# A change to a kernel

A Trainium2 kernel in raw Bass. Each change is traced through the code before it is run; then its result is given, and at the end why.

## The inputs

From the reference program:

~~~python
D_MODEL = 1024
BATCH = 1
SEQ = 256
DEPTH = 1
D_FF = 2816
RMS_EPS = 1e-6
N_DIR = 2
D_HYENA = 512
HYENA_ORDER = 2
HYENA_BANDS = 16
HYENA_EMB = 2 * HYENA_BANDS + 1
HYENA_FFN = 64
HYENA_MIN_DECAY = abs(math.log(1e-2)) / 1.5
HYENA_MAX_DECAY = abs(math.log(1e-2)) / 0.3
FILTER_EPS = 1e-6
D_RWKV = 512
RWKV_HEAD = 64
RWKV_HEADS = D_RWKV // RWKV_HEAD
DECAY_LORA = 64
AAA_LORA = 64
GATE_LORA = 160
GN_EPS = 64e-5
N_HY_IN = 3 * D_HYENA
N_RW_IN = 3 * D_RWKV + N_DIR * (DECAY_LORA + AAA_LORA) + GATE_LORA
N_GATE = 2 * D_MODEL
N_IN = N_HY_IN + N_RW_IN + N_GATE
MEM_LEN = 256
SB_HEADS = 16
SB_HEAD_DIM = 64
SB_WIDTH = SB_HEADS * SB_HEAD_DIM
SB_BLOCK = 128
SSM_EXPAND = 2
SSM_INNER = SSM_EXPAND * D_MODEL
SSM_HEAD_DIM = 64
SSM_HEADS = SSM_INNER // SSM_HEAD_DIM
SSM_GROUPS = 4
SSM_STATE = 128
SSM_CONV = 4
SSM_CHUNK = 128
SSM_CONV_DIM = SSM_INNER + 2 * SSM_GROUPS * SSM_STATE
XA_HEADS = 4
XA_HEAD_DIM = D_MODEL // XA_HEADS
_drawn_inputs = setup_inputs
def setup_inputs(seed=0):
    out = dict(first_inputs(seed))
    for name, value in second_inputs(seed + 1).items():
        if name != "x":
            out[name + "_2"] = value
    return out
def setup_inputs(seed=0):
    import zlib
    import numpy as np
    out = dict(_drawn_inputs(seed))
    spreads = {}
    factors = {'rw_w2': 2.896,
     'rw_k_k': 4.417,
     'rw_k_a': 2.758,
     'rw_ln_w': 3.828,
     'rw_ln_b': 8.0,
     'conv_b_2': 6.218,
     'g_ssm_norm_2': 4.191,
     'g_post_mix_2': 3.531,
     'g_pre_xa_2': 4.541,
     'g_mem_2': 3.031,
     'g_post_xa_2': 11.116,
     'g_pre_ffn_2': 10.798,
     'g_post_ffn_2': 22.275}
    for name, (base, spread) in spreads.items():
        noise = np.random.default_rng([zlib.crc32(name.encode()), seed]).standard_normal(out[name].shape)
        drawn = base * np.exp(spread * noise) if base else spread * noise
        out[name] = __import__('jax').numpy.asarray(drawn.astype(out[name].dtype))
    for name, factor in factors.items():
        out[name] = (out[name] * factor).astype(out[name].dtype)
    return out
~~~

## The kernel

This version passes the check below. Parts that the changes do not touch are left out, as marked.

~~~python
import math
from contextlib import ExitStack
import numpy as np
import concourse.bass as bass
from concourse import mybir
F32 = mybir.dt.float32
F32R = mybir.dt.float32r
ALU = mybir.AluOpType
ACT = mybir.ActivationFunctionType
AX = mybir.AxisListType
P = 128
T = 256
TB = T // P
D = 1024
KD = D // P
# ... lines 16 to 22 left out
CH = 32
# ... lines 24 to 26 left out
RING = 4
# ... lines 28 to 68 left out
PARAMS = {}
_n = 0
for _name, _cols in [
    ("ffn1_norm", KD), ("mix_norm", KD), ("ffn2_norm", KD), ("final_norm", KD), ("g_pre_mix", KD),
# ... lines 73 to 77 left out
]:
    PARAMS[_name] = (_n, _cols)
    _n += _cols
NPARAMS = _n
TABLES = {}
_n = 0
for _name, _cols in [
    ("ident", P), ("ones", P), ("head_ones", P), ("upper", 2 * P), ("level_n", P), ("level_t", 5 * P),
# ... lines 86 to 92 left out
def tables():
# ... lines 94 to 96 left out
    t["ones"] = np.ones((P, P))
# ... lines 98 to 107 left out
    before = (i[:, None] < i[None]).astype(float)
    t["causal"] = np.concatenate([before, np.ones((P, P)), before], 1)
# ... lines 110 to 125 left out
    tt = pos / np.float32(T - 1)
# ... lines 127 to 134 left out
    for name, (at, cols) in TABLES.items():
        out[:, at:at + cols] = t[name]
# ... lines 137 to 139 left out
        self.index, self.engine, self.order = {}, [], []
# ... lines 141 to 250 left out
def build_program(nc, w, params_in, tables_in, x_in, mem_in, lora_in, filt_in, decay_in, out):
    jobs = plan_jobs()
    counts = {}
    with ExitStack() as ctx:
        sems = {}
        def S(name):
            if name not in sems:
                sems[name] = ctx.enter_context(nc.semaphore(name))
                counts[name] = 0
            return sems[name]
# ... lines 261 to 274 left out
        ctx.enter_context(nc.sbuf_tensor("below_split", [P, words - base_words - split_words], F32))
        act_parts = ctx.enter_context(nc.sbuf_tensor("act_parts", [P, 2 * KF * T], F32R))
        h_parts = ctx.enter_context(nc.sbuf_tensor("h_parts", [P, 2 * KD * T], F32R))
        ring_parts = ctx.enter_context(nc.sbuf_tensor("ring_parts", [P, 2 * RING * KD * P], F32R))
        ACT_HI, ACT_LO = (act_parts[:, i * KF * T:(i + 1) * KF * T].rearrange("p (a b) -> p a b", a=KF) for i in range(2))
        H_HI, H_LO = (h_parts[:, i * KD * T:(i + 1) * KD * T].rearrange("p (a b) -> p a b", a=KD) for i in range(2))
        W_HI, W_LO = (ring_parts[:, i * RING * KD * P:(i + 1) * RING * KD * P]
                      .rearrange("p (a b c) -> p a b c", a=RING, b=KD) for i in range(2))
        top = [0]
        def cut(cols, *shape):
            if top[0] < base_words:
                assert top[0] + cols <= base_words
                a = base[:, top[0]:top[0] + cols]
            else:
                a = stages[:, top[0] - base_words:top[0] - base_words + cols]
            top[0] += cols
            assert top[0] <= words, top[0]
            if len(shape) == 2:
                a = a.rearrange("p (a b) -> p a b", a=shape[0], b=shape[1])
            if len(shape) == 3:
                a = a.rearrange("p (a b c) -> p a b c", a=shape[0], b=shape[1], c=shape[2])
            if len(shape) == 4:
                a = a.rearrange("p (a b c d) -> p a b c d", a=shape[0], b=shape[1], c=shape[2], d=shape[3])
            return a
        par = cut(NPARAMS)
        tab_split = TABLES["dft"][0]
        tab = cut(tab_split)
        x = cut(KD * T, KD, T)
        h = cut(KD * T, KD, T)
        ring = cut(RING * KD * P, RING, KD, P)
        root = cut(T)
        rs = cut(T)
        lora = cut(4 * HY, 4, HY)
        gate_tmp = cut(2 * T, 2, T)
        rs2 = gate_tmp[:, 0]
        c_mid = cut(28)
        c_fb = cut(2)
        c_ka = cut(4)
        c_a = cut(1)
        eps = cut(1)
        one_col = cut(1)
        gain_sq = cut(KD)
        assert base_words - top[0] in (0, 1)
        top[0] = free_from = base_words
        act_raw = cut(KF * T, KF, T)[:, 0:2]
        sq = cut(KD * T, KD, T)
        sq2 = sq.rearrange("p (a b) c -> p a (b c)", a=4)
        x2 = x.rearrange("p (a b) c -> p a (b c)", a=4)
        def param(name, i=0, rows=P):
            at, cols = PARAMS[name]
            assert i < cols
            return par[0:rows, at + i:at + i + 1]
        def table(name, rows=P):
            at, cols = TABLES[name]
            return tab[0:rows, at:at + cols]
        ident, ones, head_ones = table("ident"), table("ones"), table("head_ones")
        upper = table("upper").rearrange("p (a b) -> p a b", a=2)
        level_t = table("level_t").rearrange("p (a b) -> p a b", a=5)
        gates_dram = nc.dram_tensor("gates_dram", (P, 8, 2 * T), F32, kind="Internal").ap()
        psum = ctx.enter_context(nc.psum_tensor("psum", [P, 8, 512], F32))
        LP = [psum[:, i, :] for i in range(2)]
        MB = [psum[:, 2 + i, :] for i in range(BANKS)]
        ACC = [psum[:, 2 + i, :] for i in range(4)]
        GB = psum[:, 7, :]
        GATE_BANK = [GB, LP[0], LP[1], GB, LP[0], LP[1], GB, LP[0]]
        SS2 = psum[:, 7, T:2 * T]
        SS = psum[:, 7, 0:T]
        top[0] = free_from
        U = cut(28 * T, 28, T)
        G = cut(KH * T, KH, T)
        KK = cut(KH * T, KH, T)
        BON = cut(KH * T, KH, T)
        Y = cut(KH * T, KH, T)
        rwkv_from = top[0]
        L = cut(KH * T, KH, T)
        A = cut(KH * T, KH, T)
        AR = cut(2 * KH * T, KH, TB, 2, P)
        BE = cut(KH * T, KH, T)
        KA = cut(KH * T, KH, T)
        hat_from = top[0]
        BH = cut(KH * T, KH, T)
        KHAT = cut(KH * T, KH, T)
        hat_to = top[0]
        TM = {n: cut(TB * HY, TB, HY) for n in ("v", "alpha", "beta", "kappa")}
        BX = cut(4 * 4 * 2 * P, 4, 4, 2, P)
        KX = cut(4 * 4 * 2 * P, 4, 4, 2, P)
        WT = cut(KH * T, KH, T)
        AV = cut(TB * HY, TB, HY)
        EEND = cut(KH * NCH)
        tr_from = top[0]
        RV = cut(KH * T, KH, T)
        C = BE
        EP, EX, EN = C, KA, BH
        top[0] = tr_from
        TN = cut(4 * HY, 4, 4, P)
        TT = cut(4 * HY, 4, 4, P)
        rwkv_top = top[0]
        top[0] = hat_from
        BT = cut(2 * HY, 2, 4, P)
        PR = cut(2 * HY, 2, 4, P)
        assert top[0] <= hat_to
        top[0] = tr_from
        HS = cut((NCH + 1) * KH * 64, NCH + 1, KH * 64)
        SA = cut(TB * HY, TB, 2, HY // 2)
        assert top[0] <= rwkv_top
        top[0] = rwkv_from
        FK = cut(2 * NFREQ * HY, ORDERS, NFREQ, HY)
        FKP = cut(2 * HY, ORDERS, HY)
        sin_in = cut(T)
        sin_k = cut(T)
        sin_out = cut(2 * T, 2, T)
        assert top[0] == hat_from
        late_tab = cut(TB * 2 * T + NFREQ * T + T)
        dft = late_tab[:, 0:TB * 2 * T].rearrange("p (a b) -> p a b", a=TB)
        idft = late_tab[:, TB * 2 * T:TB * 2 * T + NFREQ * T].rearrange("p (a b) -> p a b", a=NFREQ)
        feats = late_tab[:, TB * 2 * T + NFREQ * T:]
        filt_w = cut(2 * 64 + 4 * HY)
        spectra_from = top[0]
        fsum = cut(2 * 2 * HY, ORDERS, TB, HY)
        fdiff = cut(2 * 2 * HY, ORDERS, TB, HY)
        fnorm = cut(2 * HY, ORDERS, HY)
        env_from = top[0]
        env = cut(4 * 2 * HY, TB, 4, HY)
        decay_row = cut(4 * HY, 4, HY)
        top[0] = env_from
        ZF = cut(4 * HY, 4, HY)
        Z1, Z2 = BON, KK
        top[0] = spectra_from
        ZT = cut(TB * HY, TB, HY)
        YF = cut(NFREQ * HY, NFREQ, HY)
# ... lines 405 to 452 left out
        def tell(ins, name, n=1):
            ins.then_inc(S(name), n)
            counts[name] += n
            return counts[name]
# ... lines 457 to 477 left out
        def over(a, n):
            return a.unsqueeze(1).broadcast_to([a.shape[0], n, a.shape[1]])
        def along(a, n):
            return a.unsqueeze(2).broadcast_to([a.shape[0], a.shape[1], n])
        NORMS = ["ffn1_norm", "mix_norm", "ffn2_norm", "final_norm", "g_pre_mix", "g_mem", "g_post_mix",
                 "g_pre_xa", "g_post_xa", "g_pre_ffn", "g_post_ffn"]
        X_VERSION = {"mix_norm": 1, "ffn2_norm": 2, "final_norm": 3, "g_pre_mix": 4, "g_pre_xa": 5, "g_pre_ffn": 6}
# ... lines 485 to 500 left out
        def split_tiles(eng, make, first, end):
            loops = (end - first) // RING
            if loops > 1:
                with eng.Fori(0, loops) as it:
                    for i in range(RING):
                        make(eng, first + i, it)
            else:
                loops = 0
            for n in range(first + RING * loops, end):
                make(eng, n)
        block = ctx.enter_context(nc.Block())
        @block.sync
        def _(sp):
            w_tile = [w[n] for n in range(RING)]
            for s in range(RING):
                sp.dma_start(ring[:, s].rearrange("p a b -> p (a b)"), w_tile[s]).then_inc(landed[s], 16)
            def refill(m, split, it=None):
                slot = m % RING
                if split:
                    value = SPLIT_RANK[m] + 1
                    sp.wait_ge(S("low_ready"), value if it is None else RING * it + value)
                else:
                    sp.wait_ge(S("tile_used"), m + 1 if it is None else RING * it + (m + 1))
                n = m + RING
                sp.dma_start(flat(ring[:, slot]), w[n] if it is None else w[RING * it + n]).then_inc(landed[slot], 16)
            for first, end, split in RUNS:
                end = min(end, TILES - RING)
                loops = (end - first) // RING
                if loops > 1:
                    with sp.Fori(0, loops) as it:
                        for i in range(RING):
                            refill(first + i, split, it)
                else:
                    loops = 0
                for m in range(first + RING * loops, end):
                    refill(m, split)
        @block.tensor
        def _(pe):
            begun = [0]
            accs = [0]
            blocks_split = [0]
            def mm(o, l, r, start=True, stop=True, loose=False):
                return pe.matmul(o, l, r, start=start, stop=stop, skip_group_check=loose)
            def begin(name):
                i = jobs.index[name]
                assert i == begun[0], (name, i, begun)
                begun[0] += 1
                if i >= BANKS:
                    wait_emptied(pe, jobs.order[i - BANKS][0])
                return MB[i % BANKS]
            def banks_idle():
                for name, engine, _ in reversed(jobs.order[:begun[0]][-BANKS:]):
                    wait_emptied(pe, name)
                if accs[0]:
                    pe.wait_ge(S("acc_read"), accs[0])
            def done(ins):
                tell(ins, "job_done")
            def wait_tile(n, it=None):
                value = 16 * (n // RING + 1)
                pe.wait_ge(landed[n % RING], value if it is None else 16 * it + value)
                return ring[:, n % RING]
            def norm_sum(i):
# ... lines 563 to 573 stand in the diff
                return mm(o, l_lo, r_hi, start=False, stop=stop, loose=loose)
            def wait_parts(n, it=None):
                value = SPLIT_RANK[n] + 1
                pe.wait_ge(S("low_ready"), value if it is None else RING * it + value)
                return W_HI[:, n % RING], W_LO[:, n % RING]
            def pair(name, j, rhs, it=None, parts_of=None, parts=(H_HI, H_LO)):
                g = FIRST_PAIR[name] + j
                if g >= 2:
                    engine, before = PAIR_OWNER[g - 2]
                    pe.wait_ge(S(engine + "_freed_pair"), before + 1 if it is None else before + 1 + 2 * it)
                for half in range(2):
                    if 2 * j + half >= COUNT[name]:
                        break
                    n = START[name] + 2 * j + half
                    dst = LP[g % 2][:, half * T:half * T + T]
                    if name in SPLIT:
                        hi, lo = wait_parts(n, it)
                        for k in range(KD):
                            if parts_of is not None and half == 0:
                                pe.wait_ge(S("h_low"), KD * parts_of + k + 1)
                            m = mm3(dst, hi[:, k], lo[:, k], parts[0][:, k], parts[1][:, k], k == 0, k == KD - 1)
                    else:
                        tile = wait_tile(n, it)
                        for k in range(KD):
                            m = mm(dst, tile[:, k], rhs[:, k], start=k == 0, stop=k == KD - 1)
                    m.then_inc(S("tile_used"), 1)
            def ups(name, rhs, version):
                if name not in SPLIT:
                    pe.wait_ge(S("h_ready"), KD * version)
                pairs = PAIRS[name]
                for j in range(min(2, pairs)):
                    pair(name, j, rhs, None, SPLIT_VERSION[version] if name in SPLIT and j == 0 else None)
                loops = (pairs - 2) // 2
                if COUNT[name] % 2:
                    loops = 0
                if loops > 1:
                    with pe.Fori(0, loops) as it:
                        pair(name, 2, rhs, it)
                        pair(name, 3, rhs, it)
                else:
                    loops = 0
                for j in range(2 + 2 * loops, pairs):
                    pair(name, j, rhs)
            def acc_tile(n, rhs, first, last, it=None):
                tile = wait_tile(n, it)
                for m_ in range(KD):
                    m = mm(ACC[m_ // 2][:, (m_ % 2) * T:(m_ % 2) * T + T], tile[:, m_], rhs,
                           start=first and m_ % 2 == 0, stop=last, loose=True)
                m.then_inc(S("tile_used"), 1)
            def downs(name, rhs):
                banks_idle()
                if name in SPLIT:
                    for k in range(COUNT[name]):
                        hi, lo = wait_parts(START[name] + k)
                        slot = blocks_split[0] % KD
                        blocks_split[0] += 1
                        pe.wait_ge(S("block_low"), blocks_split[0])
                        for m_ in range(KD):
                            m = mm3(ACC[m_ // 2][:, (m_ % 2) * T:(m_ % 2) * T + T], hi[:, m_], lo[:, m_],
                                    H_HI[:, slot], H_LO[:, slot], k == 0 and m_ % 2 == 0,
                                    k == COUNT[name] - 1, loose=True)
                        m.then_inc(S("tile_used"), 1)
# ... lines 636 to 640 left out
            def ffn_down(name, index):
                banks_idle()
                n0 = START[name]
                def one(k, it=None):
# ... lines 645 to 647 left out
                    at = k if it is None else RING * it + k
                    for m_ in range(KD):
                        m = mm3(ACC[m_ // 2][:, (m_ % 2) * T:(m_ % 2) * T + T], hi[:, m_], lo[:, m_],
                                ACT_HI[:, at], ACT_LO[:, at], it is None and k == 0 and m_ % 2 == 0,
                                it is None and k == KF - 1, loose=True)
# ... lines 653 to 661 left out
            def by_token(name, src, parts=(H_HI, H_LO), after_tile=None):
                banks_idle()
                for k in range(COUNT[name]):
# ... lines 665 to 668 left out
                    for b in range(TB):
                        at = slice(b * P, b * P + P)
                        for half in range(2):
                            cols = slice(half * HY, half * HY + HY)
                            if name in SPLIT:
                                m = mm3(ACC[2 * b + half], parts[0][:, k, at], parts[1][:, k, at], hi[:, cols], lo[:, cols],
                                        k == 0, k == COUNT[name] - 1, loose=True)
                            else:
                                m = mm(ACC[2 * b + half], src[:, k, at], tile[:, cols],
                                       start=k == 0, stop=k == COUNT[name] - 1, loose=True)
# ... lines 679 to 689 left out
            def fill(what, limit):
# ... lines 691 to 711 left out
                for k in range(4 * (i % 2), 4 * (i % 2) + 4):
                    m = mm(bank[:, half * T:half * T + T], tile[:, k], h[:, k], start=k == 0, stop=k == KD - 1, loose=True)
# ... lines 714 to 748 left out
            for d in range(2):
# ... lines 750 to 825 left out
                for c in range(NCH):
                    b, r = c // 4, slice(CH * (c % 4), CH * (c % 4) + CH)
                    if c % 4 == 0:
# ... lines 829 to 832 left out
                        for e in range(2):
                            for q in range(KH):
                                hd = 2 * q + e
                                u, hh = 2 * b + hd // 4, hd % 4
                                m = mm(o2[e][:, q * 64:q * 64 + 64], TT[:, u, hh], AV[:, b, hd * 64:hd * 64 + 64],
                                       start=q == 0, stop=c == 0, loose=True)
                    if c:
                        fill("hyena", 12 * d + 4 * (1 + c // 3))
                        pe.wait_ge(S("state_ready"), 7 * d + c)
                        for e in range(2):
                            er = slice(64 * e, 64 * e + 64)
                            for q in range(KH):
                                m = mm(o2[e][r, q * 64:q * 64 + 64], WT[er, q, c * CH:c * CH + CH],
                                       HS[er, c, q * 64:q * 64 + 64], start=False, stop=True, loose=True)
# ... lines 847 to 852 left out
                    for hd in range(8):
                        q, e = hd // 2, slice(64 * (hd % 2), 64 * (hd % 2) + 64)
                        mm(LP[c % 2][e, q * 64:q * 64 + 64], TM["kappa"][r, b, hd * 64:hd * 64 + 64],
                           TM["v"][r, b, hd * 64:hd * 64 + 64], start=hd < 2, stop=False, loose=True)
                    fill("hyena", 12 * d + 4 * (1 + c // 3))
                    pe.wait_ge(S("sa_ready"), 8 * d + c + 1)
                    for hd in range(8):
                        q, e = hd // 2, slice(64 * (hd % 2), 64 * (hd % 2) + 64)
                        m = mm(LP[c % 2][e, q * 64:q * 64 + 64], TM["beta"][r, b, hd * 64:hd * 64 + 64],
                               SA[r, b, hd % 2, q * 64:q * 64 + 64], start=False, stop=True, loose=True)
# ... lines 863 to 866 left out
                for pr in range(2):
                    o = begin(("y", d, pr))
                    for qq in range(2):
                        q = 2 * pr + qq
                        for e in range(2):
                            er = slice(64 * e, 64 * e + 64)
                            hd = 2 * q + e
                            for b in range(TB):
                                u, hh = 2 * b + hd // 4, hd % 4
                                cols = slice(qq * T + b * P, qq * T + b * P + P)
                                mm(o[er, cols], SA[:, b, e, q * 64:q * 64 + 64], BX[:, u, hh, 1],
                                   start=qq == 0 and b == 0, stop=False, loose=True)
                                m = mm(o[er, cols], TM["v"][:, b, hd * 64:hd * 64 + 64], KX[:, u, hh, 1],
                                       start=False, stop=True, loose=True)
                                for cc in range(4):
                                    if 4 * b + cc == 0:
                                        continue
                                    at = qq * T + b * P + cc * CH
                                    m = mm(o[er, at:at + CH], HS[er, 4 * b + cc, q * 64:q * 64 + 64],
                                           AR[er, q, b, 1, cc * CH:cc * CH + CH], start=False, stop=True, loose=True)
# ... lines 887 to 917 left out
            for o_ in range(ORDERS):
                pe.wait_ge(S("filt_sq"), 4 * (o_ + 1))
                o = begin(("filter_norm", o_))
                for i in range(4):
                    m = mm(o, ones, ZSQ[:, o_, i], start=i == 0, stop=i == 3)
# ... lines 923 to 976 left out
            def scores_into(o, i, start, stop):
                q, r = i // 2, slice(64 * (i % 2), 64 * (i % 2) + 64)
                mm(o[:, 0:T], K2[r, q, 0:P], Q[r, q, :], start=start, stop=stop, loose=True)
                return mm(o[:, T:T + P], K2[r, q, P:T], Q[r, q, P:T], start=False, stop=stop, loose=True)
            for n in range(8 + 2):
# ... lines 982 to 985 left out
                for hd in (2 * n - 2, 2 * n - 1):
                    if 1 <= n < 9:
# ... lines 988 to 991 left out
                        mm(o[:, 0:T], table("tri"), lm[:, 0:T], start=False, stop=False, loose=True)
                        mm(o[:, P:T], ones, lm[:, T:T + P], start=False, stop=True, loose=True)
                        done(mm(o[:, T:T + P], table("tri"), lm[:, T:T + P], start=False, stop=True, loose=True))
                if n >= 2:
                    q = n - 2
                    o = begin(("attend", q))
                    for e in range(2):
# ... lines 999 to 1002 left out
                        mm(o[r, 0:T], V2[:, 0, hd * 64:hd * 64 + 64], wa[:, 0:T], start=True, stop=False, loose=True)
                        m = mm(o[r, P:T], V2[:, 1, hd * 64:hd * 64 + 64], wa[:, T:T + P], start=False, stop=True, loose=True)
# ... lines 1005 to 1016 left out
            for g0 in range(0, 4, 2):
                o = begin(("cb", g0))
                for gg in range(2):
                    for b in range(TB):
                        at = (gg * TB + b) * P
                        m = mm(o[:, at:at + P], XBC[:, 16 + g0 + gg, b * P:b * P + P], XBC[:, 20 + g0 + gg, b * P:b * P + P])
# ... lines 1023 to 1034 left out
            def decay_rows(t):
                g, b, half = TURN[t]
                o = begin(("decay_rows", t))
                for i in range(4):
                    hd = 8 * g + 4 * half + i
                    m = mm(o[:, i * P:i * P + P], ident[0:32, hd:hd + 1].broadcast_to([32, P]),
                           dtf[0:32, 2, b * P:b * P + P])
                done(m)
            def ssm_y(t):
# ... lines 1044 to 1049 left out
                for i in range(4):
                    hd = 8 * g + 4 * half + i
                    dst = o[64 * (i % 2):64 * (i % 2) + 64, (i // 2) * P:(i // 2) * P + P]
                    m = mm(dst, XTM[:, b, hd * 64:hd * 64 + 64], DM[:, t % 2, i],
                           start=i < 2, stop=b == 0, loose=True)
                    if b:
                        m = mm(dst, S0[:, g, (4 * half + i) * 64:(4 * half + i) * 64 + 64], CE[:, t % 2, i],
                               start=False, stop=True, loose=True)
# ... lines 1058 to 1067 left out
            for g0 in range(0, 4, 2):
                o = begin(("group_norm", g0))
                for gg in range(2):
                    pe.wait_ge(S("gy_sq"), g0 + gg + 1)
                    for q in range(4):
                        m = mm(o[:, gg * T:gg * T + T], ones, SQ4[:, 4 * (g0 + gg) + q], start=q == 0, stop=q == 3)
# ... lines 1074 to 1120 left out
        def _(a):
            def f(o, i, func, **kw):
                return a.activation(o, i, func, **kw)
            def root_of(i):
# ... lines 1125 to 1127 left out
                tell(f(root, SS, ACT.Sqrt, scale=1.0 / D, bias=eps[:, 0:1]), "root_ready")
# ... lines 1129 to 1160 left out
            def silus(name, version):
                n0, fp = START[name], FIRST_PAIR[name]
                before = PAIR_OWNER[fp][1]
                def one(j, it=None):
# ... lines 1165 to 1170 left out
                    f(gate_tmp[:, j % 2], LP[(fp + j) % 2][:, 0:T], ACT.Silu).then_inc(S("silu_ready"), 1)
# ... lines 1172 to 1196 left out
            a.dma_start(par, params_in).then_inc(S("in_par"), 16)
# ... lines 1198 to 1208 left out
            def taps_mid(p, it):
                bank = LP[(FIRST_PAIR["conv_in"] + p) % 2]
                at = PARAMS["tap_bias"][0]
                for half in range(2):
                    blk = 4 * it + (2 * p + half)
                    ins = f(U[:, blk], bank[:, half * T:half * T + T], ACT.Identity, scale=c_mid[:, bass.ds(blk, 1)],
                            bias=par[:, bass.ds(blk + at, 1)])
# ... lines 1216 to 1346 left out
            a.wait_ge(S("second_sum"), 1)
            tell(f(root, rs2, ACT.Sqrt, bias=eps[:, 0:1]), "root_ready")
            split_h(4)
            def conv_last(p, it):
                bank = LP[(FIRST_PAIR["xbc"] + p) % 2]
                at, bt = PARAMS["conv_w"][0] + 72, PARAMS["conv_b"][0]
                for half in range(2):
                    blk = 4 * it + (2 * p + half)
                    ins = f(XBC[:, blk], bank[:, half * T:half * T + T], ACT.Identity,
                            scale=par[:, bass.ds(blk + at, 1)], bias=par[:, bass.ds(blk + bt, 1)])
# ... lines 1357 to 1359 left out
            for at, scale in ((0, 0.125), (4, 1.0)):
                with a.Fori(0, 2) as it:
                    for p in range(2):
                        ahead("qk", at + p, it)
                        a.wait_ge(S("tile_used"), START["qk"] + 2 * (at + p) + 2 + 4 * it)
                        f(G2[:, 2 * it + (at + p)], LP[(FIRST_PAIR["qk"] + p) % 2], ACT.Copy, scale=scale)\
# ... lines 1366 to 1371 left out
            def z_silu(p, it):
                bank = LP[(FIRST_PAIR["z"] + p) % 2]
# ... lines 1374 to 1416 left out
            for t in range(TURNS):
                if t + 1 < TURNS:
                    exps(t + 1)
                if t % 2:
                    j = t // 2
                    a.wait_ge(S("tile_used"), START["gates2"] + 2 * j + 2)
                    f(G2[:, j], LP[(FIRST_PAIR["gates2"] + j) % 2], ACT.Sigmoid).then_inc(S("act_freed_pair"), 1)
# ... lines 1424 to 1439 left out
            def mem_keys(name, j, to):
                a.wait_ge(S("tile_used"), START[name] + 2 * j + 2)
                f(KM2[:, to], LP[(FIRST_PAIR[name] + j) % 2], ACT.Copy).then_inc(S("act_freed_pair"), 1)
# ... lines 1443 to 1466 left out
            def xa_queries(p, it):
                bank = LP[(FIRST_PAIR["xq"] + p) % 2]
# ... lines 1469 to 1497 left out
        def _(v):
            def tt(o, i, j, op):
                return v.tensor_tensor(o, i, j, op)
# ... lines 1501 to 1505 left out
            def step(ins):
                link(v, ins, "dve_step")
# ... lines 1508 to 1532 left out
                    if split and k >= 2:
                        low_of_h(k - 2)
                if split:
                    low_of_h(KD - 2)
                    low_of_h(KD - 1)
            def residual(name, scale):
                v.wait_ge(S("tile_used"), tiles_done(name))
                for c in range(4):
                    tell(stt(x2[:, c], ACC[c], scale, x2[:, c], MUL, ADD), "x_ready")
                v.wait_ge(S("x_ready"), counts["x_ready"])
                signal("acc_read")
            def post_norm(i):
                inverse_root(i)
                for c in range(4):
                    for k in (2 * c, 2 * c + 1):
                        ins = stt(h[:, k], ACC[c][:, (k % 2) * T:(k % 2) * T + T], param(NORMS[i], k), rs, MUL, MUL)
                        if k < KD - 1:
                            step(ins)
                    if c == 3:
                        tell(ins, "acc_read")
                        v.wait_ge(S("acc_read"), counts["acc_read"])
                    tell(tt(x2[:, c], x2[:, c], flat(h[:, 2 * c:2 * c + 2]), ADD), "x_ready")
            def ffn_mul(name, index):
                n0, fp = START[name], FIRST_PAIR[name]
                def low_of_act(j, it=None):
                    value = KF * index + j + 1
                    v.wait_ge(S("act_high"), value if it is None else value + 2 * it)
                    at = j if it is None else 2 * it + j
                    tt(ACT_LO[:, at], act_raw[:, j % 2], ACT_HI[:, at].bitcast(F32), SUB).then_inc(S("act_low"), 1)
                def one(j, it=None):
                    for n in (n0 + 2 * j + 2, n0 + 2 * j + 3):
                        make_low(v, n, it)
                    value = KF * index + j + 1
                    v.wait_ge(S("silu_ready"), value if it is None else value + 2 * it)
                    if j >= 2:
                        v.wait_ge(S("act_low"), value - 2 if it is None else value - 2 + 2 * it)
                    tt(act_raw[:, j % 2], gate_tmp[:, j % 2], LP[(fp + j) % 2][:, T:2 * T], MUL)\
                        .then_inc(S("dve_freed_pair"), 1)
                    if it is not None or j:
                        low_of_act(j - 1, it)
                one(0)
                one(1)
                with v.Fori(0, (KF - 2) // 2) as it:
                    one(2, it)
                    one(3, it)
                low_of_act(KF - 1)
                down = n0 + 2 * KF
                split_tiles(v, make_low, down + 2, down + KF + (0 if name == "ffn3_up" else 2))
                counts["dve_freed_pair"] += KF
            def ahead(name, j, it=None):
                for n in (START[name] + 2 * j + 2, START[name] + 2 * j + 3):
                    make_low(v, n, it)
            tell(v.memset(eps, EPS), "consts")
            tell(v.memset(one_col, 1.0), "consts")
            v.wait_ge(S("in_par"), 32)
            at_p, at_m, at_n = (PARAMS[n][0] for n in ("tap_prev", "tap_mid", "tap_next"))
            step(ts(c_mid[:, 0:16], par[:, at_p:at_p + 16], -1.0, MUL, 1.0, ADD))
            step(tt(c_mid[:, 0:16], c_mid[:, 0:16], par[:, at_n:at_n + 16], SUB))
            tell(v.tensor_copy(c_mid[:, 16:28], par[:, at_m + 16:at_m + 28]), "coefs")
            step(ts(c_ka, par[:, PARAMS["k_a"][0]:PARAMS["k_a"][0] + 4], -1.0, MUL, 1.0, ADD))
            step(ts(c_fb[0:64], par[0:64, PARAMS["sin_b"][0]:PARAMS["sin_b"][0] + 2], param("sin_f", 0, 64), MUL))
            v.wait_ge(S("coefs"), 1)
# ... lines 1595 to 1603 stand in the diff
            residual("ffn1_down", 0.5)
            norm(1, h, x, "h_ready", None, True)
            def taps(p, it):
                bank = LP[(FIRST_PAIR["conv_in"] + p) % 2]
                v.wait_ge(S("mid_ready"), 2 * it + (p + 1))
                for half in range(2):
                    blk = 4 * it + (2 * p + half)
                    src = bank[:, half * T:half * T + T]
                    stt(U[:, blk, 1:T], src[:, 0:T - 1], par[:, bass.ds(blk + at_p, 1)], U[:, blk, 1:T], MUL, ADD)\
                        .then_inc(S("tap_step"), 1)
                v.wait_ge(S("tap_step"), 4 * it + (2 * p + 2))
                for half in range(2):
                    blk = 4 * it + (2 * p + half)
                    src = bank[:, half * T:half * T + T]
                    ins = stt(U[:, blk, 0:T - 1], src[:, 1:T], par[:, bass.ds(blk + at_n, 1)], U[:, blk, 0:T - 1], MUL, ADD)
                ins.then_inc(S("dve_freed_pair"), 1)
            with v.Fori(0, 3) as it:
                for p in range(2):
                    ahead("conv_in", p, it)
                    taps(p, it)
            ahead("conv_in", 6)
            taps(0, 3)
            taps(1, 3)
            counts["dve_freed_pair"] += 8
            v.wait_ge(S("dve_freed_pair"), counts["dve_freed_pair"])
            for q in range(KH):
                ins = ts(KK[:, q], U[:, 4 + q], param("k_k", q), MUL)
            tell(ins, "kk_raw")
            for half in range(2):
                o = wait_filled(v, ("key_norm", half))
                emptied(ts(flat(BON[:, 2 * half:2 * half + 2]), o, 1e-24, MAX), ("key_norm", half))
            v.wait_ge(S("kk_root"), 1)
            step(v.reciprocal(flat(BON), flat(BON)))
            step(tt(flat(KK), flat(KK), flat(BON), MUL))
            v.wait_ge(S("in_tab"), 16)
            def prepare(d, i):
                def R(s):
                    return s[:, :, ::-1] if d else s
                if i == 0:
                    wait_emptied(v, ("rate_lora", d, 1))
                    tell(v.tensor_tensor_scan(flat(C), table("keep32"), flat(L), 0.0, MUL, ADD), "cum_ready")
                    v.wait_ge(S("cum_ready"), 2 * d + 1)
                elif i == 1:
                    tell(tt(flat(EX), flat(C), flat(L), SUB), "cum_ready")
                    v.wait_ge(S("cum_ready"), 2 * d + 2)
                elif i == 2:
                    for q in range(KH):
                        ins = ts(L[:, q], A[:, q], param("k_a", q), MUL, c_ka[:, q:q + 1], ADD)
                    step(ins)
                elif i == 3:
                    step(tt(L, L, R(U[:, 4:8]), MUL))
                else:
                    step(tt(A, A, R(KK), MUL))
            def hyena_taps(r):
                v.wait_ge(S("hyena_mid"), r + 1)
                for half in range(2):
                    blk, src = 16 + 2 * r + half, GB[:, half * T:half * T + T]
                    ins = stt(U[:, blk, 1:T], src[:, 0:T - 1], param("tap_prev", blk), U[:, blk, 1:T], MUL, ADD)
                step(ins)
                for half in range(2):
                    blk, src = 16 + 2 * r + half, GB[:, half * T:half * T + T]
                    ins = stt(U[:, blk, 0:T - 1], src[:, 1:T], param("tap_next", blk), U[:, blk, 0:T - 1], MUL, ADD)
# ... lines 1666 to 1669 left out
            for d in range(2):
# ... lines 1671 to 1712 left out
                for c in range(NCH):
# ... lines 1714 to 1733 left out
                    st = LP[c % 2][:, 0:KH * 64].rearrange("p (a b) -> p a b", a=KH)
                    if c:
                        fr = HS[:, c].rearrange("p (a b) -> p a b", a=KH)
                        step(tt(to, fr, ends[:, :, c:c + 1].broadcast_to([P, KH, 64]), MUL))
# ... lines 1738 to 1806 left out
                    emptied(tt(FK[:, o_, m_], o, fnorm[:, o_], MUL), ("filter_dft", o_, m_))
                wait_emptied(v, ("filter_dft", o_, 3))
                step(v.tensor_copy(FKP[:, o_], FK[:, o_, 0]))
                step(v.memset(FK[0:1, o_, 2], 0.0))
                o = wait_filled(v, ("nyquist", o_))
                emptied(tt(FKP[0:1, o_], o[0:1], fnorm[0:1, o_], MUL), ("nyquist", o_))
            wait_emptied(v, ("nyquist", 1))
            for o_ in range(ORDERS):
                for pr in range(2):
                    re, im = FK[:, o_, pr], FK[:, o_, 2 + pr]
                    re_im = FKP[:, o_] if pr == 0 else re
                    o = wait_filled(v, ("dft", o_, pr))
                    tt(ZF[:, 0], o, re, MUL)
                    emptied(tt(ZF[:, 1], o, im, MUL), ("dft", o_, pr))
                    o = wait_filled(v, ("dft", o_, 2 + pr))
                    tt(ZF[:, 2], o, im, MUL)
                    emptied(tt(ZF[:, 3], o, re_im, MUL), ("dft", o_, 2 + pr))
                    wait_emptied(v, ("dft", o_, 2 + pr))
                    tt(YF[:, pr], ZF[:, 0], ZF[:, 2], SUB)
                    tell(tt(YF[:, 2 + pr], ZF[:, 1], ZF[:, 3], ADD), "spectrum_ready")
                    v.wait_ge(S("spectrum_ready"), counts["spectrum_ready"])
                if o_:
                    make_low(v, START["rw_out"])
                    make_low(v, START["rw_out"] + 1)
                    for k in range(KH):
                        low_of_block(Y, k)
                zin, dst, xg = (U[:, 24:28], Z1, U[:, 16:20]) if o_ == 0 else (Z1, Z2, U[:, 20:24])
                for half in range(2):
                    o = wait_filled(v, ("idft", o_, half))
                    for qq in range(2):
                        q = 2 * half + qq
                        step(stt(dst[:, q], zin[:, q], param("hy_d", 4 * o_ + q), o[:, qq * T:qq * T + T], MUL, ADD))
                    s2 = slice(2 * half, 2 * half + 2)
                    emptied(tt(flat(dst[:, s2]), flat(dst[:, s2]), flat(xg[:, s2]), MUL), ("idft", o_, half))
                    wait_emptied(v, ("idft", o_, half))
            m12 = M1.rearrange("p (a b) c -> p a (b c)", a=4)
            def gated(name, gate, prev, sem, free=True):
                v.wait_ge(S("tile_used"), tiles_done(name))
                for c in range(4):
                    ins = tt(gate[:, c], ACC[c], gate[:, c], MUL)
                tell(ins, "acc_read")
                v.wait_ge(S("acc_read"), counts["acc_read"])
                if prev is not None:
                    dst, other = prev
                    for c in range(4):
                        ins = tt(dst[:, c], gate[:, c], other[:, c], ADD)
                    tell(ins, sem)
            n0 = START["rw_out"]
            split_tiles(v, make_low, n0 + 2, n0 + 4)
            for k in range(KH):
                low_of_block(Z2, k)
            make_low(v, n0 + 4)
            v.wait_ge(S("gate_in"), 16)
            gated("rw_out", GATE2[:, 4:8], None, None)
            split_tiles(v, make_low, n0 + 5, n0 + 10)
            gated("hy_out", GATE2[:, 0:4], (m12, GATE2[:, 4:8]), "merged")
            for k in range(KD):
                low_of_block(M1, k)
                make_low(v, START["w_out"] + k + 2)
            residual("w_out", 1.0)
            norm(2, h, x, "h_ready", None, True)
            ffn_mul("ffn2_up", 1)
# ... lines 1869 to 1876 stand in the diff
            v.wait_ge(S("x_ready"), counts["x_ready"])
            norm(4, h, x, "h_ready", None, True)
            at_w = PARAMS["conv_w"][0]
            def taps4(p, it):
                bank = LP[(FIRST_PAIR["xbc"] + p) % 2]
                v.wait_ge(S("mid2_ready"), 2 * it + (p + 1))
                for s in (1, 2, 3):
                    if s > 1:
                        v.wait_ge(S("tap4_step"), 4 * it + (2 * p + s - 1))
                    for half in range(2):
                        blk = 4 * it + (2 * p + half)
                        src = bank[:, half * T:half * T + T]
                        ins = stt(XBC[:, blk, s:T], src[:, 0:T - s], par[:, bass.ds(blk + (at_w + 24 * (3 - s)), 1)],
                                  XBC[:, blk, s:T], MUL, ADD)
                    ins.then_inc(S("tap4_step") if s < 3 else S("dve_freed_pair"), 1)
            with v.Fori(0, 6) as it:
                for p in range(2):
                    ahead("xbc", p, it)
                    taps4(p, it)
            counts["dve_freed_pair"] += 12
            make_low(v, START["dt"] + 2)
            v.wait_ge(S("tile_used"), tiles_done("dt"))
            bank = LP[FIRST_PAIR["dt"] % 2]
            r = slice(0, 32)
            tell(ts(dtf[r, 0], bank[r, 0:T], param("dt_bias", 0, 32), ADD), "dve_freed_pair")
            split_tiles(v, make_low, START["qk"] + 2, START["z"] + 2)
            v.wait_ge(S("tile_used"), tiles_done("v"))
            for b in range(TB):
                for half in range(2):
                    ins = v.tensor_copy(V2[:, b, half * HY:half * HY + HY], ACC[2 * b + half])
            tell(ins, "acc_read")
            split_tiles(v, make_low, START["z"] + 2, START["z"] + COUNT["z"])
            v.wait_ge(S("dve_freed_pair"), counts["dve_freed_pair"])
            tell(stt(dtf[r, 1], dtf[r, 0], -1.0, dtf[r, 0], MUL, MIN), "dt_neg")
            for n in range(8 + 2):
                if n == 1:
                    v.wait_ge(S("dt_log"), 1)
                    step(stt(dtf[r, 0], dtf[r, 0], 0.0, dtf[r, 1], MAX, ADD))
                    step(ts(dtf[r, 3], dtf[r, 0], c_a[r, 0:1], MUL))
                    step(v.memset(dtf[r, 5], 1.0))
                    step(v.memset(dtf[r, 5, 0:T:P], 0.0))
                    step(v.tensor_tensor_scan(dtf[r, 2], dtf[r, 5], dtf[r, 3], 0.0, MUL, ADD))
                    tell(ts(dtf[r, 4, 0:P], dtf[r, 2, 0:P], -1.0, MUL, dtf[r, 2, P - 1:P], ADD), "dte_arg")
                if n < 8:
                    for hd in (2 * n, 2 * n + 1):
                        o = wait_filled(v, ("scores", hd))
                        if hd >= 4:
                            v.wait_ge(S("log_ready"), hd - 3)
                        step(ts(SP[:, hd % 4], o[:, 0:3 * P], 0.0, MAX))
                        tell(stt(NEG[:, hd % 4], SP[:, hd % 4], -2.0, o[:, 0:3 * P], MUL, ADD), "neg_abs")
                    for hd in (2 * n, 2 * n + 1):
                        v.wait_ge(S("neg_log"), hd + 1)
                        emptied(tt(SP[:, hd % 4], SP[:, hd % 4], NEG[:, hd % 4], ADD), ("scores", hd))
                if n >= 2:
                    o = wait_filled(v, ("attend", n - 2))
                    emptied(v.tensor_copy(OT[:, n - 2], o[:, 0:T]), ("attend", n - 2))
            for g0 in range(0, 4, 2):
                o = wait_filled(v, ("cb", g0))
                emptied(tt(CBT[:, g0:g0 + 2].rearrange("p a b c -> p (a b) c"), four(o), over(table("until"), 4), MUL),
                        ("cb", g0))
            wait_emptied(v, ("small_turns",))
# ... lines 1938 to 2047 left out
        def _(g_):
# ... lines 2049 to 2055 left out
            for d in range(2):
                g_.wait_ge(S("dir_ready"), d + 1)
                ends = EEND.unsqueeze(2).broadcast_to([P, KH * NCH, CH])
# ... lines 2059 to 2096 left out
def weight_stream(i):
# ... lines 2098 to 2110 left out
    at = np.cumsum([0, D, D, D, 2 * D, 3 * D, 32, D, D])
    q, k, v, z, xbc, dt, ga, gs = (w2[:, at[n]:at[n + 1]] for n in range(8))
# ... lines 2113 to 2130 left out
def parameters(i):
# ... lines 2132 to 2139 left out
    p = {n: cols(i[n]) for n in ("ffn1_norm", "mix_norm", "ffn2_norm", "final_norm")}
# ... lines 2141 to 2151 left out
    for name, (_, n) in PARAMS.items():
        assert p[name].shape == (P, n), (name, p[name].shape)
    return np.concatenate([p[name] for name in PARAMS], 1)
# ... lines 2155 to 2180 left out
~~~

## The check

Each version is built for the chip and then run in the instruction-level simulator with its race detector on. The run must end, and the outputs must be finite and agree with the reference within bounds. A version can fail by a data race, a semaphore race, a deadlock, NaN or inf, wrong values, a read of memory that it has not written, or a refusal by the build. The simulator fills memory that was never written with NaN and refuses most reads of bytes that still belong to an earlier tile.

## Change 1, to the kernel above

~~~diff
--- before.py
+++ after.py
@@ -563,11 +563,12 @@
                 for c in range(4):
                     pe.wait_ge(S("sq_ready"), 4 * sums_before(i) + c + 1)
                     for k in (2 * c, 2 * c + 1):
-                        m = mm(SS, ones, sq[:, k], start=k == 0, stop=k == KD - 1, loose=i == 3)
-                        if i == 3:
-                            m = mm(SS2, gain_sq[:, k:k + 1].broadcast_to([P, P]), sq[:, k], start=False,
-                                   stop=k == KD - 1, loose=True)
+                        m = mm(SS, ones, sq[:, k], start=k == 0, stop=k == KD - 1)
                 tell(m, "ssq_done")
+                if i == 3:
+                    for k in range(KD):
+                        m = mm(SS2, gain_sq[:, k:k + 1].broadcast_to([P, P]), sq[:, k], start=k == 0, stop=k == KD - 1)
+                    tell(m, "second_psum")
             def mm3(o, l_hi, l_lo, r_hi, r_lo, start, stop, loose=False):
                 mm(o, l_hi, r_hi, start=start, stop=False, loose=loose)
                 mm(o, l_hi, r_lo, start=False, stop=False, loose=loose)
@@ -1595,9 +1596,9 @@
             signal("coefs")
             for c in range(4):
                 v.wait_ge(S(f"in_x{c}"), 16)
-            step(tt(gain_sq, par[:, PARAMS["final_norm"][0]:PARAMS["final_norm"][0] + KD],
-                    par[:, PARAMS["final_norm"][0]:PARAMS["final_norm"][0] + KD], MUL))
             norm(0, h, x, "h_ready", START["ffn1_up"], True)
+            at = PARAMS["final_norm"][0]
+            step(tt(gain_sq, par[:, at:at + KD], par[:, at:at + KD], MUL))
             v.wait_ge(S("c_a_exp"), 1)
             step(ts(c_a[0:32], c_a[0:32], -1.0, MUL))
             ffn_mul("ffn1_up", 0)
@@ -1869,8 +1870,10 @@
             residual("ffn2_down", 0.5)
             inverse_root(3)
             step(stt(rs2, rs, 1.0 / D, rs, MUL, MUL))
-            tell(tt(rs2, rs2, SS2, MUL), "second_sum")
             for k in range(KD):
+                if k == 4:
+                    v.wait_ge(S("second_psum"), 1)
+                    tell(tt(rs2, rs2, SS2, MUL), "second_sum")
                 ins = stt(x[:, k], x[:, k], param(NORMS[3], k), rs, MUL, MUL)
                 if k % 2:
                     tell(ins, "x_ready")
~~~

### Trace

1. The diff, hunk by hunk.
- `norm_sum`: for `i == 3` the `SS2` matmuls leave the `k` loop. They now run after `tell(m, "ssq_done")`, with `start=k == 0`, and end in a new semaphore `second_psum`. All matmuls here lose `loose`. Touched: PSUM bank 7, `sq`, `gain_sq`.
- Vector preamble: the `gain_sq` product moves from before `norm(0, ...)` to after it, with a local `at`.
- Vector tail of `final_norm`: the `rs2 * SS2` product moves to `k == 4` of the `x` loop, behind `v.wait_ge(S("second_psum"), 1)`.

2. Placement in PSUM. `SS = psum[:, 7, 0:T]` and `SS2 = psum[:, 7, T:2 * T]`, with psum shaped `[P, 8, 512]` in F32. SS occupies bytes 0 to 1023 of bank 7, and SS2 occupies bytes 1024 to 2047 of the same bank. Both span 128 partitions, so all four quadrants are shared.

3. Matmul order after the change, for `i == 3`. With c = 0, after the wait on `sq_ready`, k = 0 starts SS and k = 1 adds. With c = 1 and c = 2, k = 2 to 5 add. With c = 3, k = 6 adds and k = 7 stops the group. `tell(m, "ssq_done")` sits on that k = 7 matmul. Then SS2 runs k = 0 to 7, with `start=True` at k = 0 and `second_psum` on the last.

4. Does the second start damage the SS sum? On trn2 a first matmul clears the written bits of the whole 2 KiB bank for the quadrants it writes, but not the data. The SS group has already ended at k = 7, and matmuls complete in program order. No later matmul adds to SS, so its data stays. In SS2, k = 0 overwrites and k = 1 to 7 find bits set by k = 0 on their own columns. The two sums are now sequential groups, so losing `loose` leaves no interleaved group. The arithmetic closes.

5. Operands. `gain_sq[:, k:k + 1].broadcast_to([P, P])` and `sq[:, k]` are the same operands as before, F32 in SBUF, with PSUM output of 256 columns. The shape is unchanged and stays inside one bank.

6. Who reads SS, and when? The Scalar queue has `tell(f(root, SS, ACT.Sqrt, scale=1.0 / D, bias=eps[:, 0:1]), "root_ready")` in `root_of`. Its wait is among the lines left out, but the only signal printed for a finished SS is `ssq_done`. The final root is needed by `inverse_root(3)`, which the Vector queue runs before the loop that waits on `second_psum`. Nothing printed makes `root_of` wait for `second_psum`.

7. Before the change, what separated that read from PE writes to bank 7? For `i == 3` the last `m` of k = 7 was the SS2 matmul, so `ssq_done` fired only when all 16 matmuls had completed. The Scalar read of SS came after every bank 7 write of the norm.

8. After the change, `ssq_done` fires with the eighth matmul. PE then issues `m = mm(SS2, gain_sq...` eight times with no wait between the `tell` and the loop. The Scalar engine is released by the same event and reads 256 columns of bank 7. Each SS2 matmul writes 256 columns of bank 7 on all partitions. Is there any edge from the root read to these matmuls? None: the PE block has no wait in those lines, and the semaphore they raise comes after them. The reverse edge would require `root_of` to wait for `second_psum`, which no printed line gives.

9. Does it matter that the columns are disjoint? The Trainium skill's PSUM page states that TensorE writing and ScalarE reading one bank and quadrant at once is a collision even at disjoint columns, and that guarding must be by bank and quadrant. It also says colliding reads mostly return wrong data. The first SS2 matmul additionally acts on the whole bank's written bits, which includes the SS half. So the access pair is a bank conflict that nothing orders.

10. The Vector side of `second_psum`. PE raises it once, in `norm_sum(3)`. The Vector queue waits for 1 at k = 4 and then reads SS2. The PE writes are complete by then. The Scalar read of SS is also over, since `inverse_root(3)` needs `root`. That read by Vector is ordered. The semaphore has one increment and one wait, so no ambiguous count exists.

11. Could the wait hang? PE needs only `sq_ready` for norm 3, which comes before `inverse_root(3)` can end. The SS2 matmuls need nothing from the `x` loop. Vector passes at k = 4. Scalar waits `second_sum` 1 before `tell(f(root, rs2, ACT.Sqrt, bias=eps[:, 0:1]), "root_ready")`, and it is raised at k = 4. No cycle appears.

12. `rs2` is `gate_tmp[:, 0]`. It is written by `step(stt(rs2, rs, 1.0 / D, rs, MUL, MUL))`, and `step` links the instruction to a wait. The `x` updates for k = 0 to 3 touch only `x`, the norm gain and `rs`. The later product reads a settled `rs2`. The second overwrite of `root` follows `second_sum`, which follows the use of the first root by `inverse_root(3)`. This closes.

13. Reuse of `sq`. The SS2 matmuls now read `sq[:, k]` after `ssq_done`. `sq` lies in the staged region shared with `U` and other stage buffers. Norm 4 takes its root from `rs2`, so the printed code shows no squares written for it. The Scalar work after `a.wait_ge(S("second_sum"), 1)` is behind the SS2 matmuls, and the Vector work from k = 4 on is too. The first four `x` updates write `x`, which is in the base region. No overwrite of `sq` is seen.

14. The `gain_sq` move. It reads `par`, guarded by `v.wait_ge(S("in_par"), 32)` earlier. `gain_sq = cut(KD)` is its own base region. The write is now after norm 0, yet long before norm 3, and `step` waits for it before the Vector queue goes on to `ffn_mul("ffn1_up", 0)`. PE reads it only after the norm 3 `sq_ready` signals, which depend on residuals the Vector queue makes later. `at` is a new local and the later closures assign their own `at` or use `at_p`, `at_n`, `at_w`. This closes.

15. Weighing. The values, counts, reuse and `gain_sq` all hold. The one fault is bank 7: PE writes SS2 while the Scalar engine takes the square root of SS, both released by the completion of the same matmul. The overlap is met on the ordinary schedule, because neither side has anything else to wait for. The remaining doubt is the hidden wait in `root_of` and how the detector treats disjoint columns of one bank. The forecast is a race reported on PSUM bank 7 at the final norm.

Verdict before the run: it fails with a data race (chance of passing: 13 in 100).

### Result

The version failed with a data race.

~~~text
PsumBankConflict: PSUM bank conflict (core 0): Activation READ(psum) and the earlier PE WRITE(psum) both use PSUM bank 7, partitions 0-31, and nothing orders them: the earlier instruction is PE instruction #5454 and engine Activation is only synchronized with PE instructions through #5446.
Prior Instruction I-4136 :  PE Matmult out=[dt.float32@psum_set+3840:[[4096, 128], [1, 256]]] in=[dt.float32@stages_set+7424:[[38040, 128], [1, 256]], dt.float32@base_set+15167:[[15168, 128], [0, 128]]] start_tensor_calc=False stop_tensor_calc=True tile_size=(128, 128) tile_position=(0, 0)  update:S[second_psum]++1
Current Instruction I-8652 : ACT Activation wait:S[ssq_done]>=4 out=[dt.float32@base_set+12051:[[15168, 128], [1, 256]]] in=[dt.float32@psum_set+3584:[[4096, 128], [1, 256]], dt.float32@base_set+15158:[[15168, 128], [1, 1]], 0.0009765625, 0] func=ActivationFunctionType.Sqrt  update:S[root_ready]++1
~~~

## Trying a fix

Step 8 found this, with step 9 for the disjoint columns: I-8652, the Activation read of SS behind ssq_done>=4, has no order against the SS2 matmuls up to I-4136 (PE #5454, second_psum); Activation knows only #5446, eight earlier. The matmuls must wait for that read.

~~~diff
--- before.py
+++ after.py
@@ -567,4 +567,5 @@
                 tell(m, "ssq_done")
                 if i == 3:
+                    pe.wait_ge(S("first_root_used"), 1)
                     for k in range(KD):
                         m = mm(SS2, gain_sq[:, k:k + 1].broadcast_to([P, P]), sq[:, k], start=k == 0, stop=k == KD - 1)
@@ -1870,5 +1871,6 @@
             residual("ffn2_down", 0.5)
             inverse_root(3)
-            step(stt(rs2, rs, 1.0 / D, rs, MUL, MUL))
+            tell(stt(rs2, rs, 1.0 / D, rs, MUL, MUL), "first_root_used")
+            v.wait_ge(S("first_root_used"), 1)
             for k in range(KD):
                 if k == 4:
~~~

The rs2 product follows inverse_root(3), which needs the root, so its signal orders the Scalar read before every SS2 matmul. Vector keeps its own wait on rs2 and needs no SS2 value before k == 4, so no cycle appears. The new semaphore has one increment and avoids guessing the root_ready count. The remaining risks are left-out waits, another user of bank 7, and a second fault that the first hid; they look small. Chance of passing: 88 in 100.

The patched version passed the check.

The run confirms that the Sqrt read and the SS2 matmuls are now ordered; the patched version was not run on a chip. That `inverse_root(3)` waits for the root rests on left-out lines, which the pass supports. The patch cures the fault with more order than it needs: the matmuls wait for Vector's inverse root and `rs2` product too. With both sums in bank 7, their overlap with the root had to go; the overlap with the inverse root and that product is given up besides, and the overlap with `x` updates 0 to 3 stays. The moved `gain_sq` product was not tested alone.

## Why change 1 failed

The deciding rule is in the Trainium skill's PSUM page and in the message: two engines may not use one bank and quadrant at once, even at disjoint columns. In the passing kernel the k = 7 SS2 matmul was `m`, so `ssq_done` followed every bank 7 write of the norm. A chip would be exposed too: when the accesses overlap, it raises `PSUM_COLLISION` and colliding reads mostly return wrong data. Not run on a chip.

The trace in hindsight. The forecast was right. Step 8 decided it, with step 9 supplying the bank rule. The message settles both open doubts of step 15: the Sqrt waits on `ssq_done>=4` and not on `second_psum`, and the detector objects to disjoint columns. Steps 6, 8 and 15 rested on the left-out wait of `root_of`.

Step 10 holds: by Vector's read at k = 4 the Scalar read of SS is over, since `inverse_root(3)` needs `root`. That does not order the Scalar read against the SS2 writes. The patched version uses the same dependence of `inverse_root(3)` on `root`, but brings it back to PE ahead of those writes. Step 13 rested partly on left-out lines for who next writes `sq`.

Step 15 is loose in "both released by the completion of the same matmul": the Sqrt waits for that completion, while the SS2 matmuls follow in PE queue order with no wait, as step 8 says. The conclusion is unaffected.

To carry over. When a completion signal is moved ahead of further matmuls, list every PSUM read or write of another engine that it releases and compare banks and quadrants, not columns, with the matmuls that now follow the signal. Where they share both, something must order them.
